# A change to a kernel

A Trainium2 kernel in Tile. Each change is traced through the code before it is run; then its result is given, and at the end why.

## The inputs

From the reference program:

~~~python
D_MODEL = 2048
BATCH = 1
SEQ = 512
DEPTH = 1
SGU_WIDTH = D_MODEL // 2
SGU_CHUNK = 128
SGU_GROUPS = 8
SGU_GROUP_DIM = SGU_WIDTH // SGU_GROUPS
HY_WIDTH = D_MODEL // 2
HY_ORDER = 2
HY_SHORT = 3
HY_EMB = 33
HY_BANDS = (HY_EMB - 1) // 2
HY_FILTER_HIDDEN = 64
HY_DIRS = 2
HY_DECAY_TARGET = 1e-2
HY_FAST_DECAY = 0.3
HY_SLOW_DECAY = 1.5
HY_FILTER_INIT_SCALE = 0.05
N_BRANCHES = 2
D_FF = 4 * D_MODEL
IN_WIDTH = 2 * SGU_WIDTH + (HY_ORDER + 1) * HY_WIDTH + N_BRANCHES * D_MODEL
N_MOD = 6
DEEPNORM_ALPHA = (2.0 * DEPTH) ** 0.25
DEEPNORM_BETA = (8.0 * DEPTH) ** -0.25
LN_EPS = 1e-5
kernel_name = "hybrid_gmlp_hyena_deepnorm_adaln_block"
~~~

The reference program's inputs, by name, type and shape:

~~~text
x: float32 [1, 512, 2048]
c: float32 [1, 2048]
w_ada: float32 [1, 2048, 12288]
b_ada: float32 [1, 12288]
w_in: float32 [1, 2048, 9216]
b_in: float32 [1, 9216]
sgu_ln_g: float32 [1, 1024]
sgu_ln_b: float32 [1, 1024]
sgu_w: float32 [1, 8, 128, 128]
sgu_b: float32 [1, 8, 128]
hy_conv_w: float32 [1, 3, 3072]
hy_conv_b: float32 [1, 3072]
hy_w1: float32 [1, 33, 64]
hy_b1: float32 [1, 64]
hy_w2: float32 [1, 64, 64]
hy_b2: float32 [1, 64]
hy_freq: float32 [1, 64]
hy_w3: float32 [1, 64, 4096]
hy_skip: float32 [1, 2, 1024]
w_branch_a: float32 [1, 1024, 2048]
w_branch_b: float32 [1, 1024, 2048]
w_o: float32 [1, 2048, 2048]
b_o: float32 [1, 2048]
ln1_g: float32 [1, 2048]
ln1_b: float32 [1, 2048]
w_m1: float32 [1, 2048, 8192]
b_m1: float32 [1, 8192]
w_m2: float32 [1, 8192, 2048]
b_m2: float32 [1, 2048]
ln2_g: float32 [1, 2048]
ln2_b: float32 [1, 2048]
~~~

## The kernel

This version passes the check below. Parts that the changes do not touch are left out, as marked.

~~~python
import math
from contextlib import ExitStack
import numpy as np
import concourse.bass as bass
import concourse.tile as tile
from concourse import mybir
from concourse._compat import with_exitstack
from concourse.masks import make_identity
F32 = mybir.dt.float32
F32R = mybir.dt.float32r
AF = mybir.ActivationFunctionType
OP = mybir.AluOpType
PSUM = bass.MemoryType.PSUM
DRAM = bass.MemoryType.DRAM
P = 128
D = 2048
L = 512
KC = D // P
W = 1024
FF = 8192
SLAB = 8
NSLAB = FF // (SLAB * P)
HID = 64
EMB = 33
LN_EPS = 1e-5
ALPHA = 2.0 ** 0.25
N2 = 2 * L
TWO_PI = 2.0 * math.pi
# ... lines 29 to 31 left out
MAGIC = 1.5 * 2.0 ** 23
@with_exitstack
def block_kernel(ctx: ExitStack, tc: tile.TileContext, t):
    nc = tc.nc
    const = ctx.enter_context(tc.tile_pool(name="const", bufs=1))
    heap = ctx.enter_context(tc.tile_pool(name="heap", bufs=39))
    actp = ctx.enter_context(tc.tile_pool(name="actp", bufs=KC))
    wts = ctx.enter_context(tc.tile_pool(name="wts", bufs=3))
    small = ctx.enter_context(tc.tile_pool(name="small", bufs=2))
    dram = ctx.enter_context(tc.tile_pool(name="dram", bufs=1, space=DRAM))
    psum = ctx.enter_context(tc.tile_pool(name="psum", bufs=8, space=PSUM))
    ALL = slice(0, L)
    HALVES = slice(0, L // 2), slice(L // 2, L)
    def slot(name, dt=F32):
        return heap.tile([P, 512], dt, name=name, tag="slot")
    def slot_pair(name):
        return slot(name + "h", F32R), slot(name + "l", F32R)
    def act_pair(kc):
        both = actp.tile([P, 1024], F32R, name=f"act{kc}", tag="act")
        return both[:, 0:512], both[:, 512:1024]
    def bank(name):
        return psum.tile([P, 512], F32, name=name, tag="bank")
    def f32(ap):
        return ap.bitcast(F32)
    def load(dst, src):
        nc.sync.dma_start(dst, src)
        return dst
    def split(src, hi, lo):
        nc.scalar.copy(hi, src)
        nc.vector.tensor_tensor(lo, src, f32(hi), op=OP.subtract)
    def blocks():
        w_in, w_o, w1, w2 = t["w_in"], t["w_o"], t["w_m1"], t["w_m2"]
        for kp in range(8):
            for cg in (4, 5):
                yield w_in, cg, kp
        def groups():
            for cg in (6, 7, 8, 9, 14):
                yield w_in, cg
            for cg in range(4):
                if cg < 3:
                    yield w_in, 15 + cg
                yield t["w_b"], cg
            for cg in (2, 3, 10, 0, 1):
                yield w_in, cg
            for cg in range(4):
                yield t["w_a"], cg
                if cg < 3:
                    yield w_in, 11 + cg
            for cg in (0, 1, 2, 3, 3):
                yield w_o, cg
            for s in range(NSLAB):
                n = SLAB // 4
                if s == 0:
                    yield w1, 0
                for cg in range(n):
                    yield w1, s * n + cg
                for cg in (0, 1, 2, 3) if s < NSLAB - 1 else (0, 1, 2, 3, 3):
                    yield w2, s * 4 + cg
        for w, cg in groups():
            for kp in range(w.shape[1]):
                yield w, cg, kp
    class Weights:
        def __init__(self):
            self.blocks = blocks()
            self.raw, self.ready, self.ahead, self.done = [], [], 1, False
        def load(self):
            w, cg, kp = next(self.blocks, (None, 0, 0))
            if w is None:
                self.done = True
                return
            raw = wts.tile([P, 1024], F32, name="wraw", tag="wraw")
            load(raw, w[cg, kp])
            self.raw.append((raw, (w.name, cg, kp)))
        def prepare(self):
            while self.raw and len(self.ready) <= self.ahead:
                raw, what = self.raw.pop(0)
                hi = wts.tile([P, 1024], F32R, name="whi", tag="whi")
                lo = wts.tile([P, 1024], F32R, name="wlo", tag="wlo")
                split(raw, hi, lo)
                self.ready.append((hi, lo, what))
                self.load()
        def take(self, w, cg, kp):
            self.prepare()
            hi, lo, what = self.ready.pop(0)
            assert what == (w.name, cg, kp), (what, w.name, cg, kp)
            return hi, lo
    weights = Weights()
    background = []
    def dense_steps(out, w, cg, pairs, act, tok=ALL, by_token=False, stages=None, tail=False):
        n = tok.stop - tok.start
        full = [bank(f"d{i}") for i in range(4)]
        out.extend(b[:, :n] for b in full)
        def products(i, kp, hi, lo):
            for j in range(2):
                kc = 2 * kp + j
                ah, al = act[kc]
                first, last = kc == 0, kc == 2 * pairs - 1
                if by_token:
                    s = slice(i * P, (i + 1) * P)
                    c = slice(512 * j, 512 * (j + 1))
                    terms = (ah[:, s], hi[:, c]), (ah[:, s], lo[:, c]), (al[:, s], hi[:, c])
                else:
                    s = slice(512 * j + i * P, 512 * j + (i + 1) * P)
                    terms = (hi[:, s], ah[:, tok]), (hi[:, s], al[:, tok]), (lo[:, s], ah[:, tok])
                for m, (a, b) in enumerate(terms):
                    nc.tensor.matmul(out[i], a, b, start=first and m == 0, stop=last and m == 2)
                if not tail or kp < pairs - 2:
                    yield
        kept = []
        for kp in range(pairs):
            hi, lo = weights.take(w, cg, kp)
            if tail and kp >= pairs - 2:
                kept.append((kp, hi, lo))
                if len(kept) == 2:
                    for i in range(4):
                        for k_ in kept:
                            for _ in products(i, *k_):
                                pass
                        for f in (stages or {}).get("tail", ()) if i == 1 else ():
                            f()
            else:
                live = [products(i, kp, hi, lo) for i in range(4)]
                for _ in range(2):
                    for g in live:
                        next(g)
            for f in (stages or {}).get(kp, ()):
                f()
            if background:
                background.pop(0)()
            yield
    def dense(*args, **kw):
        out = []
        for _ in dense_steps(out, *args, **kw):
            pass
        return out
    def rstd_of(var):
        ve, sd, y, q, r = (small.tile(list(var.shape), F32, name=f"rs{k}", tag=f"rs{k}") for k in range(5))
        nc.vector.tensor_scalar(ve, var, LN_EPS, None, op0=OP.add)
        nc.scalar.activation(sd, ve, AF.Sqrt)
        nc.vector.reciprocal(y, sd)
        nc.vector.tensor_mul(q, y, y)
        nc.vector.tensor_mul(q, q, ve)
        nc.vector.tensor_scalar(q, q, -0.5, 1.5, op0=OP.mult, op1=OP.add)
        nc.vector.tensor_mul(r, y, q)
        return r
    def cload(name, shape):
        return load(const.tile(list(shape), F32, name="c_" + name), t[name])
    hw1 = cload("hw1", (EMB, HID))
    featT = load(slot("featT")[:EMB], t["featT"])
    hcol = cload("hcol", (HID, 3))
    hw2 = cload("hw2", (HID, HID))
    bada = cload("bada", (P, 6, KC))
    cond = const.tile([P, D], F32, name="cond")
    for h in range(4):
        c_ = slice(512 * h, 512 * (h + 1))
        load(cond[:, c_], t["c"][:, c_].broadcast_to([P, 512]))
    ident = const.tile([P, P], F32, name="ident")
    make_identity(nc, ident)
    inv_d = const.tile([P, 1], F32, name="inv_d")
    nc.vector.memset(inv_d, 1.0 / D)
    mean4 = const.tile([P, P], F32, name="mean4")
    nc.vector.memset(mean4, 1.0 / 512.0)
    dots = const.tile([P, 6, KC, 2], F32, name="dots")
    mod = const.tile([P, 6, KC], F32, name="mod")
    class Modulation:
        def __init__(self, order, room=lambda: 0):
            self.order, self.raw, self.room = [(m, kc, h) for m, kc in order for h in range(2)], [], room
        def load(self):
            early = sum(r[0] for r in self.raw)
            more = early < min(self.room(), 8)
            if self.order and (more or len(self.raw) - early < 3):
                m, kc, h = self.order.pop(0)
                if more:
                    raw = actp.tile([P, 1024], F32, name="araw", tag="act")
                else:
                    raw = wts.tile([P, 1024], F32, name="araw", tag="araw")
                load(raw, t["ada"][m, kc, h])
                self.raw.append((more, raw, m, kc, h))
        def step(self):
            _, raw, m, kc, h = self.raw.pop(0)
            nc.vector.scalar_tensor_tensor(raw, raw, 1.0, cond[:, 1024 * h:1024 * (h + 1)], op0=OP.mult,
                                           op1=OP.mult, accum_out=dots[:, m, kc, h:h + 1])
            if len(self.raw) < 8:
                self.load()
    def mod_sum(m, kc):
        nc.vector.tensor_tensor(mod[:, m, kc], dots[:, m, kc, 0], dots[:, m, kc, 1], op=OP.add)
        nc.vector.tensor_tensor(mod[:, m, kc], mod[:, m, kc], bada[:, m, kc], op=OP.add)
    spec = dram.tile([2, 2, 4, 2, P, 512], F32, name="spec")
    hfb = const.tile([HID, 2], F32, name="hfb")
    nc.vector.tensor_scalar(hfb, hcol[:, 0:2], hcol[:, 2:3], None, op0=OP.mult)
    class Sine:
        def __init__(self, w, x, hid, out):
            self.out = out[:HID]
            ps = bank("flt")
            nc.tensor.matmul(ps[:HID], w, x, start=True, stop=True)
            nc.scalar.activation(self.out, ps[:HID], AF.Identity, bias=hfb[:, hid:hid + 1], scale=hcol[:, 2:3])
        def finish(self):
            s, k, x = self.out, slot("sine_k")[:HID], slot("sine_x")[:HID]
            nc.vector.tensor_scalar(k, s, 1.0 / TWO_PI, MAGIC, op0=OP.mult, op1=OP.add)
            for c in (C1, C2, C3):
                nc.vector.tensor_scalar(x, k, -MAGIC, -c, op0=OP.add, op1=OP.mult)
                nc.vector.tensor_tensor(s, s, x, op=OP.add)
            nc.vector.tensor_scalar(s, s, math.pi, -math.pi, op0=OP.min, op1=OP.max)
            nc.scalar.activation(s, s, AF.Sin)
            return s
    def table(name, tiles):
        out = [load(slot(name), t[name][i]) for i in range(tiles)]
        def columns(k):
            return out[k // 4][:, k % 4 * P:(k % 4 + 1) * P]
        return columns
    class Forward:
        def __init__(self, src, cs):
            self.src, self.cs = src, cs
        def minus(self, out, a, b):
            if self.cs:
                nc.vector.scalar_tensor_tensor(out, a, -1.0, b, op0=OP.mult, op1=OP.add)
            else:
                nc.vector.tensor_tensor(out, a, b, op=OP.subtract)
        def even(self):
            ee = bank("f_ee")
            nc.tensor.matmul(ee, fc(4 * self.cs), self.src[0], start=True, stop=True)
            self.e0, self.ea = slot("bf_e0"), slot("bf_ea")
            nc.scalar.copy(self.e0, ee)
            self.eo = bank("f_eo")
            nc.tensor.matmul(self.eo, fc(4 * self.cs + 1), self.src[2], start=True, stop=True)
        def odd(self):
            self.o = []
            for cols in ((2, 3), (6, 8)) if self.cs == 0 else ((6, 7), (2, 9)):
                o = bank("f_o")
                for i, k in enumerate(cols):
                    nc.tensor.matmul(o, fc(k), self.src[2 * i + 1], start=(i == 0), stop=(i == 1))
                self.o.append(o)
        def sums(self, tiles):
            nc.vector.tensor_tensor(self.ea, self.e0, self.eo, op=OP.add)
            self.minus(self.e0, self.e0, self.eo)
            for half, e in enumerate((self.ea, self.e0)):
                o = self.o[half]
                nc.vector.tensor_tensor(tiles[half], e, o, op=OP.add)
                self.minus(tiles[2 + half], e, o)
    PARTS = [(o, hf, cs) for o, hf in ((1, 1), (1, 0), (0, 0), (0, 1)) for cs in range(2)]
    class Filters:
        def __init__(self):
            self.one = Sine(hw1, featT, 0, slot("sine"))
            self.a2 = slot("sine")
            nc.gpsimd.memset(self.a2[HID:], 0.0)
            nc.gpsimd.memset(self.a2[HID:HID + 1, 0:1], 1.0)
            self.src, self.raw, self.stores, self.kept, self.win = [], [], [], {}, []
        def middle(self):
            self.two = Sine(hw2, self.one.finish(), 1, self.a2)
        def ready(self):
            self.two.finish()
            self.a2 = self.a2.rearrange("h (p k) -> h k p", k=4)
        def fetch(self, n):
            o, hf, cs = PARTS[n]
            if cs == 0:
                w = [slot("w3") for _ in range(2)]
                for d in range(2):
                    load(w[d][:HID], t["w3"][o, hf, d])
                both = slot("w3p")
                load(both[HID:HID + 1], t["skip"][o, hf:hf + 1])
                self.raw.append((w, both))
            if n in (0, 2):
                for i in (2, 3) if hf else (0, 1):
                    self.win.append(load(actp.tile([P, 1024], F32, name="win", tag="act"), t["win"][i]))
        def mixed(self, n):
            if n % 2 == 0:
                self.w, self.sum = self.raw.pop(0)
                wf, wb = (w[:HID] for w in self.w)
                nc.gpsimd.tensor_tensor(self.sum[:HID], wf, wb, op=OP.add)
                nc.gpsimd.tensor_tensor(wf, wf, wb, op=OP.subtract)
# ... lines 302 to 314 left out
        def store(self):
            for dst, x in self.stores:
                nc.sync.dma_start(dst, x)
            self.stores = []
# ... lines 319 to 324 left out
            def finish():
                fw.sums(sp)
                if o or hf:
                    self.stores.extend((spec[o, hf, i, cs], sp[i]) for i in range(4))
                else:
                    self.kept[hf, cs] = sp
            return finish
    h1 = []
    def first_input(kc, xt):
        mod_sum(slice(0, 2), kc)
        hi, lo = act_pair(kc)
        sc, sh = mod[:, 1, kc:kc + 1], mod[:, 0, kc:kc + 1]
        nc.scalar.activation(hi, xt, AF.Identity, bias=sh, scale=sc)
        nc.scalar.activation(xt, xt, AF.Identity, bias=sh, scale=sc)
        nc.gpsimd.tensor_tensor(lo, xt, f32(hi), op=OP.subtract)
        h1.append((hi, lo))
# ... lines 341 to 356 left out
    for s_, c_ in zip(silu, quarters):
# ... lines 358 to 363 left out
    for s_, c_ in zip(silu, quarters):
        nc.vector.tensor_tensor(c_, c_, s_, op=OP.mult)
# ... lines 366 to 369 left out
    def x_load():
        if len(xt) < KC:
            xt.append(load(slot("xT"), t["xT"][len(xt)]))
    def x_chunk():
        x_load()
        for _ in range(4):
            ada.step()
        first_input(len(h1), xt[len(h1)])
    x_load()
    fc = table("fwd", 3)
# ... lines 380 to 384 left out
    for n in range(8):
# ... lines 386 to 391 left out
        if n < 6:
            flt.mixed(n + 2)
        sums = flt.transform(n)
        x_chunk()
        if n == 0:
            x_chunk()
        if n < 7:
            flt.store()
        sums()
        if 4 <= n < 7:
            weights.load()
        if n == 6:
            weights.prepare()
    flt.win = []
    ps_v = [], []
    two = [dense_steps(ps, t["w_in"], 4 + i, 8, h1) for i, ps in enumerate(ps_v)]
    yv = []
    for kp in range(8):
        if kp < 7:
            x_chunk()
        for i, group in enumerate(two):
            next(group)
            if kp == 7:
                next(group, None)
                yv.append(short_conv(ps_v[i], 0, i))
        if kp == 1:
            bin_c = cload("bin", (P, 72))
            hcw = cload("hcw", (P, 24, 4))
            cb = const.tile([P, 24], F32, name="cb")
        if kp == 4:
            nc.vector.tensor_tensor(cb, hcw[:, :, 1], bin_c[:, 16:40], op=OP.mult)
            nc.vector.tensor_tensor(cb, cb, hcw[:, :, 3], op=OP.add)
    flt.store()
    weights.ahead = 2
    def to_tokens(src, cl, dst):
        ps = bank("tr")
        for i in range(4):
            nc.tensor.transpose(ps[:, i * P:(i + 1) * P], src[i].rearrange("c (p k) -> c k p", k=4)[:, cl, :], ident)
        x = slot("tok")
        nc.scalar.copy(x, ps)
        dst.append(x)
    class Conv:
        def __init__(self, o, hf):
            self.o, self.hf, self.u, self.c, self.s, self.k = o, hf, [], [], [], []
        def odd(self):
            self.fw = [Forward(self.u, cs) for cs in range(2)]
            got = []
            for cs in range(2):
                one, three, x, y = bank("f_1"), bank("f_3"), slot("odd"), slot("odd")
                nc.tensor.matmul(three, fc(4 * cs + 3), self.u[3], start=True, stop=True)
                nc.scalar.copy(x, three)
                nc.tensor.matmul(one, fc(4 * cs + 2), self.u[1], start=True, stop=True)
                nc.vector.tensor_tensor(y, one, x, op=OP.add)
                nc.vector.tensor_tensor(x, one, x, op=OP.subtract)
                got.append((y, x))
            (ca, sb), (sa, cb) = got
            self.fw[0].o, self.fw[1].o = (ca, cb), (sa, sb)
        def even(self, cs):
            fw, out = self.fw[cs], (self.c, self.s)[cs]
            fw.even()
            out.extend([slot("fw"), slot("fw"), *fw.o])
            fw.sums(out)
        def fetch(self, i):
            if self.o or self.hf:
                self.k.append([load(slot("spec"), spec[self.o, self.hf, i, cs]) for cs in range(2)])
            else:
                self.k.append([flt.kept[self.hf, cs][i] for cs in range(2)])
        def times(self, i):
            ck, sk = self.k[i]
            c_, s_, x = self.c[i], self.s[i], slot("prod")
            nc.vector.tensor_tensor(x, s_, sk, op=OP.mult)
            nc.vector.tensor_tensor(sk, c_, sk, op=OP.mult)
            nc.vector.tensor_tensor(c_, c_, ck, op=OP.mult)
            nc.vector.tensor_tensor(s_, s_, ck, op=OP.mult)
            nc.vector.tensor_tensor(c_, c_, x, op=OP.subtract)
            nc.vector.tensor_tensor(s_, s_, sk, op=OP.add)
        def fold(self, part):
            def both(a, b):
                s = slot("sum")
                nc.vector.tensor_tensor(s, a, b, op=OP.add)
                nc.vector.tensor_tensor(a, a, b, op=OP.subtract)
                return s, a
# ... lines 474 to 487 left out
    COLUMN = 0, 2, 1, 3
    def inverse(y, cl, gate, dst):
        ps = bank("inv")
        for cs in range(2):
            nc.tensor.matmul(ps, ic(4 * cs + COLUMN[cl]), y[cl][cs], start=(cs == 0), stop=(cs == 1))
        nc.vector.tensor_tensor(gate, ps, gate, op=OP.mult)
        dst.append(gate)
    Bp = []
    def inverse_T(conv, i, gate):
        s = slice(i * P, (i + 1) * P)
        ps = bank("inv2")
        for cl in range(4):
            for cs in range(2):
                nc.tensor.matmul(ps[:, cl * P:(cl + 1) * P], conv.y[cl][cs][:, s], ic(4 * cs + COLUMN[cl]),
                                 start=(cs == 0), stop=(cs == 1))
        g = gate.rearrange("c (p k) -> c p k", k=4)
        nc.vector.tensor_tensor(g, ps.rearrange("c (k p) -> c p k", k=4), g, op=OP.mult)
        bh, bl = slot_pair("B")
        split(gate, bh, bl)
        Bp.append((bh, bl))
    def do(f, *args):
        return lambda: f(*args)
    c1, c2 = [Conv(0, hf) for hf in range(2)], [Conv(1, hf) for hf in range(2)]
    xg = [], []
    def into(conv, src):
        return {1: [do(to_tokens, src, cl, conv.u) for cl in range(2)],
                2: [do(to_tokens, src, cl, conv.u) for cl in range(2, 4)],
                3: [do(conv.odd)], 4: [do(conv.even, 0), do(conv.fetch, 0)], 5: [do(conv.even, 1), do(conv.fetch, 1)],
                6: [do(conv.times, 0), do(conv.fetch, 2)], 7: [do(conv.times, 1), do(conv.fetch, 3)]}
    def between(conv):
        return {0: [do(conv.times, 2)], 1: [do(conv.times, 3)], 2: [do(conv.fold, 0)], 3: [do(conv.fold, 1)],
                4: [do(conv.fold, 2)]}
    def out_of(conv, gate, dst, after):
        return {1: [do(to_tokens, gate, cl, dst) for cl in range(2)],
                2: [do(to_tokens, gate, cl, dst) for cl in range(2, 4)],
                3: [lambda: [inverse(conv.y, cl, dst[cl], got) for cl in (0, 2)]],
                4: [lambda: [inverse(conv.y, cl, dst[cl], got) for cl in (1, 3)], lambda: after.u.extend(dst)],
                6: [do(after.odd)], 7: [do(after.even, 0)]}
    def merged(*parts):
        out = {}
        for p_ in parts:
            for k, v in p_.items():
                out.setdefault(k, []).extend(v)
        return out
# ... lines 532 to 534 left out
    ic = table("inv", 2)
    def last(conv):
        return {1: [do(conv.even, 1), do(conv.fetch, 0)], 2: [do(conv.times, 0), do(conv.fetch, 1)],
                3: [do(conv.times, 1), do(conv.fetch, 2)], 4: [do(conv.times, 2), do(conv.fetch, 3)],
                5: [do(conv.times, 3)], 6: [do(conv.fold, 0)], 7: [do(conv.fold, 1), do(conv.fold, 2)]}
    def back(conv, gates, first):
        return {first + i: [do(inverse_T, conv, i, gates[i])] for i in range(4)}
    x20 = short_conv(dense(t["w_in"], 8, 8, h1, stages=merged(
        between(c1[1]), out_of(c1[0], yx0, xg[0], c2[0]))), 2, 0)
    x21 = short_conv(dense(t["w_in"], 9, 8, h1, stages=merged(last(c2[0]), out_of(c1[1], yx1, xg[1], c2[1]))), 2, 1)
    ada = Modulation((m, kc) for m in (2, 4, 3, 5) for kc in range(KC))
    def gate(branch, cg, stages=None):
        ps = dense(t["w_in"], 10 + 4 * branch + cg, 8, h1, stages=stages)
        out = []
        for i in range(4):
            n = 40 + 16 * branch + 4 * cg + i
            s_ = slot("sg")
            nc.scalar.activation(s_, ps[i], AF.Sigmoid, bias=bin_c[:, n:n + 1], scale=1.0)
            out.append(s_)
        return out
# ... lines 555 to 559 left out
    for cg in range(4):
# ... lines 561 to 563 left out
        ps = dense(t["w_b"], cg, 4, Bp)
# ... lines 565 to 568 left out
    mv = const.tile([P, 4, 2], F32, name="mv")
    st = const.tile([P, 4, 2, 6], F32, name="st")
    for hf in range(2):
        bb = load(slot("bvb"), t["b_v"][hf:hf + 1].broadcast_to([P, 512]))
        ps = dense(t["w_in"], 2 + hf, 8, h1, by_token=True)
# ... lines 574 to 580 left out
    def normed():
        for i in range(4):
            nc.vector.bn_aggr(mv[:, i], st[:, i])
        return rstd_of(mv[:, :, 1])
    def norm_rows(hf):
        return [load(slot("sln"), t[n][hf:hf + 1].broadcast_to([P, 512])) for n in ("sgu_g", "sgu_lb")]
    def norm(hf, i):
        (lg, lb), z = ln_rows[hf], zv[i][hf]
        nc.vector.tensor_scalar(z, z, mv[:, i, 0:1], rv[:, i:i + 1], op0=OP.subtract, op1=OP.mult)
        nc.vector.tensor_tensor(z, z, lg, op=OP.mult)
        nc.vector.tensor_tensor(z, z, lb, op=OP.add)
    def rows(hf):
        sgu_rows[hf] = load(slot("sw"), t["sgu_w"][hf]), load(slot("sb"), t["sgu_b"][hf:hf + 1].broadcast_to([P, 512]))
    def spatial(hf, k, out):
        sw, sb = sgu_rows[hf]
        s = slice(k * P, (k + 1) * P)
        ps = bank("mix")
        for i in range(4):
            nc.tensor.matmul(ps[:, i * P:(i + 1) * P], zv[i][hf][:, s], sw[:, s], start=True, stop=True)
        m_ = slot("mixed")
        nc.vector.tensor_tensor(m_.rearrange("c (n q) -> c n q", n=4), ps.rearrange("c (n q) -> c n q", n=4),
                                sb[:, None, s].to_broadcast([P, 4, P]), op=OP.add)
        out.append(m_)
# ... lines 604 to 608 left out
    stages = {1 + i: [do(norm, 0, i)] for i in range(4)}
    stages.update({5: [do(norm, 1, 0)], 6: [do(norm, 1, 1), do(rows, 0)], 7: [do(norm, 1, 2), do(norm, 1, 3)]})
    sg = gate(0, 0, stages)
    for hf in range(2):
        stages = {k: [do(spatial, k // 3, i, mixed[k // 3]) for i in (2 * (k % 3) - 2, 2 * (k % 3) - 1)]
                  for k in (1, 2, 4, 5)} if hf == 0 else {}
        if hf == 0:
            stages[3] = [do(rows, 1)]
        ps = dense(t["w_in"], hf, 8, h1, stages=stages)
        for i in range(4):
            u, n = slot("u"), 4 * hf + i
            nc.scalar.activation(u, ps[i], AF.Gelu, bias=bin_c[:, n:n + 1], scale=1.0)
            nc.vector.tensor_tensor(mixed[hf][i], mixed[hf][i], u, op=OP.mult)
        for u in mixed[hf]:
            Ap.append(slot_pair("A"))
            split(u, *Ap[-1])
    mp = []
    def parts(kc):
        hi, lo = act_pair(kc)
        split(mix[kc], hi, lo)
        mp.append((hi, lo))
    for cg in range(4):
        if cg:
            sg = gate(0, cg)
        ps = dense(t["w_a"], cg, 4, Ap,
                   stages={k: [do(parts, 3 * k + j) for j in range(3)] for k in range(4)} if cg == 3 else None)
        for i in range(4):
            m_ = mix[4 * cg + i]
            nc.vector.tensor_tensor(sg[i], sg[i], ps[i], op=OP.mult)
            nc.vector.tensor_tensor(m_, m_, sg[i], op=OP.add)
    assert not background
    for m in (2, 4, 3, 5):
        mod_sum(m, slice(0, KC))
    for kc in range(12, KC):
        parts(kc)
    class Norm:
        def __init__(self):
            self.s, self.s2, self.shift = slot("ln_s"), slot("ln_s2"), slot("ln_k")
            self.rs, self.mr = slot("ln_r"), slot("ln_m")
        def first(self, chunks):
            tot = slot("ln_t")
            nc.vector.tensor_tensor(tot, chunks[0], chunks[1], op=OP.add)
            for c_ in chunks[2:]:
                nc.vector.tensor_tensor(tot, tot, c_, op=OP.add)
            ps = bank("ln_shift")
            nc.tensor.matmul(ps, mean4, tot, start=True, stop=True)
            nc.scalar.copy(self.shift, ps)
        def shifted(self, c_):
            nc.vector.tensor_tensor(c_, c_, self.shift, op=OP.subtract)
        def add(self, chunks, fresh=False, tok=ALL):
            s, s2 = self.s[:, tok], self.s2[:, tok]
            sq = []
            for c_ in chunks:
                sq.append(s2 if fresh and not sq else slot("ln_sq")[:, tok])
                nc.scalar.activation(sq[-1], c_, AF.Square)
            for i, c_ in enumerate(chunks):
                if fresh and i == 0:
                    nc.gpsimd.tensor_copy(s, c_)
                else:
                    nc.gpsimd.tensor_tensor(s, s, c_, op=OP.add)
                    nc.vector.tensor_tensor(s2, s2, sq[i], op=OP.add)
        def sums(self, tok):
            ps = bank("ln_ps")
            for k, acc in enumerate((self.s, self.s2)):
                for i in range(2):
                    c0 = tok.start + i * P
                    nc.tensor.matmul(ps[:, 2 * k + i:2 * k + i + 1], acc[:, c0:c0 + P], inv_d, start=True, stop=True)
            m = small.tile([P, 4], F32, name="ln_m", tag="ln_m")
            nc.vector.tensor_copy(m, ps[:, 0:4])
            v = small.tile([P, 2], F32, name="ln_v", tag="ln_v")
            nc.vector.tensor_mul(v, m[:, 0:2], m[:, 0:2])
            nc.vector.tensor_tensor(v, m[:, 2:4], v, op=OP.subtract)
            nc.vector.tensor_scalar(v, v, 0.0, None, op0=OP.max)
            r = rstd_of(v)
            nc.vector.scalar_tensor_tensor(m[:, 0:2], m[:, 0:2], -1.0, r, op0=OP.mult, op1=OP.mult)
            self.cols = r, m
        def spread(self, tok):
            ps = bank("ln_b")
            for k, src in enumerate(self.cols):
                for i in range(2):
                    c0 = (2 * k + i) * P
                    nc.tensor.matmul(ps[:, c0:c0 + P], src[:, i:i + 1].to_broadcast([P, P]), ident,
                                     start=True, stop=True)
            nc.scalar.copy(self.rs[:, tok], ps[:, 0:256])
            nc.scalar.copy(self.mr[:, tok], ps[:, 256:512])
        def scale(self, x, tok):
            nc.vector.tensor_tensor(x, x, self.rs[:, tok], op=OP.mult)
        def move(self, x, tok, eng):
            eng.tensor_tensor(x, x, self.mr[:, tok], op=OP.add)
    warm = small.tile([P, 1], F32, name="warm", tag="warm")
    nc.scalar.activation(warm, inv_d, AF.Sqrt)
    cols = cload("cols", (P, 6, KC))
    bm1 = cload("bm1", (P, FF // P))
    b_o, ln1_g, ln1_b, b_m2, ln2_g, ln2_b = (cols[:, i] for i in range(6))
    lnc = const.tile([P, 5, KC], F32, name="lnc")
    gbo, a2, s2, ag, ab = (lnc[:, i] for i in range(5))
    g1, sc2, sh2, g2 = mod[:, 2], mod[:, 4], mod[:, 3], mod[:, 5]
    nc.vector.tensor_mul(gbo, g1, b_o)
    nc.vector.tensor_mul(a2, ln1_g, sc2)
    nc.vector.tensor_mul(s2, ln1_b, sc2)
    nc.vector.tensor_tensor(s2, s2, sh2, op=OP.add)
    nc.vector.tensor_scalar(ag, ln1_g, ALPHA, None, op0=OP.mult)
    nc.vector.tensor_mul(ab, g2, b_m2)
    nc.vector.scalar_tensor_tensor(ab, ln1_b, ALPHA, ab, op0=OP.mult, op1=OP.add)
    r1 = []
    ln1 = Norm()
    def residual_load(cg):
        r1.extend(load(slot("xr"), t["xT"][n]) for n in range(4 * cg, 4 * cg + 4))
    def residual(n):
        nc.scalar.activation(r1[n], r1[n], AF.Identity, bias=gbo[:, n:n + 1], scale=ALPHA)
    def add_to(ln, ps, gate_, cg, count, tok=ALL):
        xs = [r1[n][:, tok] for n in range(4 * cg, 4 * cg + 4)]
        for i, x in enumerate(xs):
            nc.vector.scalar_tensor_tensor(x, ps[i], gate_[:, 4 * cg + i:4 * cg + i + 1], x, op0=OP.mult, op1=OP.add)
        if count:
            ln.add(xs, tok=tok)
    def first_group(ln):
        ln.first(r1[:4])
        for x in r1[:4]:
            ln.shifted(x)
        ln.add(r1[:4], True)
    h2 = []
    def normal_1(k, tok):
        if len(h2) <= k < KC:
            h2.append(act_pair(k))
        j = k - 2
        if j >= 0:
            x = r1[j][:, tok]
            hi, lo = (h[:, tok] for h in h2[j])
            h = slot("h2")[:, tok]
            nc.gpsimd.tensor_scalar(h, x, a2[:, j:j + 1], s2[:, j:j + 1], op0=OP.mult, op1=OP.add)
            nc.scalar.activation(hi, x, AF.Identity, bias=s2[:, j:j + 1], scale=a2[:, j:j + 1])
        if k < KC:
            ln1.scale(r1[k][:, tok], tok)
            ln1.move(r1[k][:, tok], tok, nc.gpsimd)
        if j >= 0:
            nc.vector.tensor_tensor(lo, h, f32(hi), op=OP.subtract)
    def normal_stages(tok, first, k0):
        return {k: [do(normal_1, i, tok) for i in range(k0 + 2 * (k - first), min(k0 + 2 * (k - first) + 2, KC + 2))]
                for k in range(first, 8)}
    for cg in range(4):
        stages = {2: [do(residual, 4 * cg + i) for i in range(4)]}
        if cg == 0:
            stages[0] = [do(residual_load, 0)]
            stages[4] = stages.pop(2)
        if cg < 3:
            stages[5] = [do(residual_load, cg + 1)]
        if cg == 1:
            stages[2] = stages[2] + [do(first_group, ln1)]
        if cg:
            stages[3] = [(lambda n=n: ln1.shifted(r1[n])) for n in range(4 * cg, 4 * cg + 4)]
        if cg < 3:
            add_to(ln1, dense(t["w_o"], cg, 8, mp, stages=stages), g1, cg, cg > 0)
        else:
            add_to(ln1, dense(t["w_o"], 3, 8, mp, HALVES[0], stages=stages, tail=True), g1, 3, True, HALVES[0])
    add_to(ln1, dense(t["w_o"], 3, 8, mp, HALVES[1], stages=merged(
        {2: [do(ln1.sums, HALVES[0])], 3: [do(ln1.spread, HALVES[0])]}, normal_stages(HALVES[0], 4, 0)), tail=True),
           g1, 3, True, HALVES[1])
    def hidden(ps, n0, f, tok=ALL):
        for i in range(4):
            n = n0 + i
            if len(f) <= i + n0 % SLAB:
                f.append(slot_pair("f"))
            fh, fl = (x[:, tok] for x in f[i + n0 % SLAB])
            r = slot("relu")[:, tok]
            nc.scalar.activation(r, ps[i], AF.Relu, bias=bm1[:, n:n + 1], scale=1.0)
            nc.scalar.activation(fh, r, AF.Square)
            nc.vector.tensor_tensor(r, r, r, op=OP.mult)
            nc.vector.tensor_tensor(fl, r, f32(fh), op=OP.subtract)
    def skip_path(k):
        nc.gpsimd.tensor_scalar(r1[k], r1[k], ag[:, k:k + 1], ab[:, k:k + 1], op0=OP.mult, op1=OP.add)
    def normal_2(k, tok):
        if k < KC:
            ln2.scale(r1[k][:, tok], tok)
        if 0 <= k - 1 < KC:
            ln2.move(r1[k - 1][:, tok], tok, nc.vector if k % 3 == 0 else nc.gpsimd)
        if k >= 2:
            x = r1[k - 2][:, tok]
            nc.scalar.activation(x, x, AF.Identity, bias=ln2_b[:, k - 2:k - 1], scale=ln2_g[:, k - 2:k - 1])
            nc.sync.dma_start(t["out"][k - 2][:, tok], x)
    w1, w2 = t["w_m1"], t["w_m2"]
    n1 = SLAB // 4
    for s in range(NSLAB):
        f = []
        for cg in range(n1):
            n0 = s * SLAB + 4 * cg
            if n0 == 0:
                hidden(dense(w1, 0, 8, h2, HALVES[0], stages=merged(
                    normal_stages(HALVES[0], 0, 8), {2: [do(ln1.sums, HALVES[1])], 4: [do(ln1.spread, HALVES[1])]},
                    normal_stages(HALVES[1], 5, 0))), 0, f, HALVES[0])
                hidden(dense(w1, 0, 8, h2, HALVES[1], stages=normal_stages(HALVES[1], 0, 6)), 0, f, HALVES[1])
            else:
                stages = {k: [do(skip_path, 2 * k + j) for j in range(2)] for k in range(8)} if n0 == 4 else None
                hidden(dense(w1, n0 // 4, 8, h2, stages=stages), n0, f)
        if s < NSLAB - 1:
            for cg in range(4):
                add_to(None, dense(w2, 4 * s + cg, SLAB // 2, f), g2, cg, False)
            continue
        ln2 = Norm()
        for cg in range(3):
            stages = {}
            if cg == 1:
                stages = {2: [do(first_group, ln2)], 3: [(lambda n=n: ln2.shifted(r1[n])) for n in range(4, 8)]}
            if cg == 2:
                stages = {k: [(lambda n=n: ln2.shifted(r1[n])) for n in range(8 + 2 * k, 10 + 2 * k)] for k in range(4)}
            add_to(ln2, dense(w2, 4 * s + cg, SLAB // 2, f, stages=stages), g2, cg, cg > 0)
        add_to(ln2, dense(w2, 4 * s + 3, SLAB // 2, f, HALVES[0], tail=True), g2, 3, True, HALVES[0])
        ps = dense(w2, 4 * s + 3, SLAB // 2, f, HALVES[1], tail=True,
                   stages={1: [do(ln2.sums, HALVES[0])], "tail": [do(ln2.spread, HALVES[0])] + [
                       do(normal_2, k, HALVES[0]) for k in range(3)]})
        add_to(ln2, ps, g2, 3, True, HALVES[1])
        for k in range(3, 6):
            normal_2(k, HALVES[0])
        ln2.sums(HALVES[1])
        for k in range(6, 11):
            normal_2(k, HALVES[0])
        ln2.spread(HALVES[1])
        for k in range(11, KC + 2):
            normal_2(k, HALVES[0])
        for k in range(KC + 2):
            normal_2(k, HALVES[1])
def _transforms():
    k, p = np.arange(128), np.arange(128)
    def angles(cl):
        return math.pi * (((2 * k[None, :] + 1) * (4 * p + cl)[:, None]) % (2 * N2)) / N2
    cols = [fn(angles(cl)) for fn in (np.cos, np.sin) for cl in (0, 2, 1, 3)]
    fwd = np.zeros((3, 128, 512), np.float32)
    inv = np.zeros((2, 128, 512), np.float32)
    for i, m in enumerate(cols + [-cols[7], -cols[3]]):
        fwd[i // 4, :, i % 4 * 128:(i % 4 + 1) * 128] = m
        if i < 8:
            inv[i // 4, :, i % 4 * 128:(i % 4 + 1) * 128] = m.T / L
    return fwd, inv
def _features():
    f = np.float32
    tt = np.linspace(0.0, 1.0, L).astype(f)[:, None]
    omega = f(2.0 * math.pi) * np.arange(L, dtype=f)[:, None] / f(L)
    bands = np.linspace(1e-4, (EMB - 1) // 2 - 1, (EMB - 1) // 2).astype(f)[None, :]
    arg = (bands * omega).astype(f)
    feats = np.concatenate([tt, np.cos(arg), -np.sin(arg)], axis=-1).astype(f)
    lo, hi = math.log(1e-2) / 1.5, math.log(1e-2) / 0.3
    deltas = np.abs(np.linspace(lo, hi, W)).astype(f)[None, :]
    win = np.exp((-tt * deltas).astype(f)).astype(f)
    return np.ascontiguousarray(feats.T), win
def _blocks(w, pairs_last=True):
    k, n = w.shape
    a = w.reshape(k // 256, 2, 128, n // 512, 512).transpose(3, 0, 2, 1, 4)
    return np.ascontiguousarray(a).reshape(n // 512, k // 256, 128, 1024)
def _layout(x, c, w_ada, b_ada, w_in, b_in, sgu_ln_g, sgu_ln_b, sgu_w, sgu_b,
            hy_conv_w, hy_conv_b, hy_w1, hy_b1, hy_w2, hy_b2, hy_freq, hy_w3, hy_skip,
            w_branch_a, w_branch_b, w_o, b_o, ln1_g, ln1_b,
            w_m1, b_m1, w_m2, b_m2, ln2_g, ln2_b):
    con = np.ascontiguousarray
    col = lambda v: con(v.reshape(-1, 128).T)
    feats, win = _features()
    fwd, inv = _transforms()
# ... lines 865 to 890 left out
def kernel(**inputs):
# ... lines 892 to 896 left out
    for name, a in arrays.items():
        feed[f"in_{name}"] = a
        t[name] = nc.dram_tensor(f"in_{name}", a.shape, mybir.dt.from_np(a.dtype), kind="ExternalInput").ap()
    t["out"] = nc.dram_tensor("out_0", (KC, 128, L), F32, kind="ExternalOutput").ap()
# ... lines 901 to 906 left out
~~~

## The check

Each version is built for the chip and then run in the instruction-level simulator with its race detector on. The run must end, and the outputs must be finite and agree with the reference within bounds. A version can fail by a data race, a semaphore race, a deadlock, NaN or inf, wrong values, a read of memory that it has not written, or a refusal by the build. The simulator fills memory that was never written with NaN and refuses most reads of bytes that still belong to an earlier tile. Tile gives a tile its slot at its first write; tiles of one tag take their slots in the order in which the code first writes them, while other ready work may be reordered; a deadlock over slots is found when the kernel is built. The race detector takes semaphore waits and drains, with what follows from them, as order. Queue order serves between TensorE's matmuls and transposes, except in the row-tile case below; on another engine it does not order a compute instruction's write after an earlier compute instruction's read, whatever the distance. It also counts as data races, when nothing orders them, two engines on one PSUM bank and 32-partition quadrant, reads included; two matmuls from different row tiles of one tiling mode into one bank and quadrant; and two Pool instructions in which different Q7 cores both read or both write the same 16 partitions, the cores being counted from each operand's start partition. A wait on an engine's compute instruction covers its earlier compute instructions. Most reads of SBUF or PSUM bytes last written under another tensor's name are refused, padding included.

## Change 1, to the kernel above

~~~diff
--- before.py
+++ after.py
@@ -77,7 +77,7 @@
                 yield t["w_a"], cg
                 if cg < 3:
                     yield w_in, 11 + cg
-            for cg in (0, 1, 2, 3, 3):
+            for cg in (0, 1, 2, 3, 2, 3):
                 yield w_o, cg
             for s in range(NSLAB):
                 n = SLAB // 4
@@ -85,7 +85,7 @@
                     yield w1, 0
                 for cg in range(n):
                     yield w1, s * n + cg
-                for cg in (0, 1, 2, 3) if s < NSLAB - 1 else (0, 1, 2, 3, 3):
+                for cg in (0, 1, 2, 3) if s < NSLAB - 1 else (0, 1, 2, 3, 2, 3):
                     yield w2, s * 4 + cg
         for w, cg in groups():
             for kp in range(w.shape[1]):
@@ -166,7 +166,7 @@
         return out
     def rstd_of(var):
         ve, sd, y, q, r = (small.tile(list(var.shape), F32, name=f"rs{k}", tag=f"rs{k}") for k in range(5))
-        nc.vector.tensor_scalar(ve, var, LN_EPS, None, op0=OP.add)
+        nc.vector.tensor_scalar(ve, var, 0.0, LN_EPS, op0=OP.max, op1=OP.add)
         nc.scalar.activation(sd, ve, AF.Sqrt)
         nc.vector.reciprocal(y, sd)
         nc.vector.tensor_mul(q, y, y)
@@ -226,11 +226,11 @@
             nc.tensor.matmul(ps[:HID], w, x, start=True, stop=True)
             nc.scalar.activation(self.out, ps[:HID], AF.Identity, bias=hfb[:, hid:hid + 1], scale=hcol[:, 2:3])
         def finish(self):
-            s, k, x = self.out, slot("sine_k")[:HID], slot("sine_x")[:HID]
+            s, k = self.out, slot("sine_k")[:HID]
             nc.vector.tensor_scalar(k, s, 1.0 / TWO_PI, MAGIC, op0=OP.mult, op1=OP.add)
+            nc.vector.tensor_scalar(k, k, -MAGIC, None, op0=OP.add)
             for c in (C1, C2, C3):
-                nc.vector.tensor_scalar(x, k, -MAGIC, -c, op0=OP.add, op1=OP.mult)
-                nc.vector.tensor_tensor(s, s, x, op=OP.add)
+                nc.vector.scalar_tensor_tensor(s, k, -c, s, op0=OP.mult, op1=OP.add)
             nc.vector.tensor_scalar(s, s, math.pi, -math.pi, op0=OP.min, op1=OP.max)
             nc.scalar.activation(s, s, AF.Sin)
             return s
@@ -403,11 +403,13 @@
         if n == 6:
             weights.prepare()
     flt.win = []
+    weights.ahead = 2
     ps_v = [], []
     two = [dense_steps(ps, t["w_in"], 4 + i, 8, h1) for i, ps in enumerate(ps_v)]
     yv = []
     for kp in range(8):
         if kp < 7:
+            weights.prepare()
             x_chunk()
         for i, group in enumerate(two):
             next(group)
@@ -422,7 +424,6 @@
             nc.vector.tensor_tensor(cb, hcw[:, :, 1], bin_c[:, 16:40], op=OP.mult)
             nc.vector.tensor_tensor(cb, cb, hcw[:, :, 3], op=OP.add)
     flt.store()
-    weights.ahead = 2
     def to_tokens(src, cl, dst):
         ps = bank("tr")
         for i in range(4):
@@ -645,6 +646,7 @@
         def __init__(self):
             self.s, self.s2, self.shift = slot("ln_s"), slot("ln_s2"), slot("ln_k")
             self.rs, self.mr = slot("ln_r"), slot("ln_m")
+            self.rest = []
         def first(self, chunks):
             tot = slot("ln_t")
             nc.vector.tensor_tensor(tot, chunks[0], chunks[1], op=OP.add)
@@ -667,20 +669,27 @@
                 else:
                     nc.gpsimd.tensor_tensor(s, s, c_, op=OP.add)
                     nc.vector.tensor_tensor(s2, s2, sq[i], op=OP.add)
+        def add_last(self, chunks, tok):
+            for c_ in chunks:
+                sq = slot("ln_sq")[:, tok]
+                nc.scalar.activation(sq, c_, AF.Square)
+                self.rest.append((c_, sq))
         def sums(self, tok):
             ps = bank("ln_ps")
             for k, acc in enumerate((self.s, self.s2)):
                 for i in range(2):
                     c0 = tok.start + i * P
-                    nc.tensor.matmul(ps[:, 2 * k + i:2 * k + i + 1], acc[:, c0:c0 + P], inv_d, start=True, stop=True)
-            m = small.tile([P, 4], F32, name="ln_m", tag="ln_m")
-            nc.vector.tensor_copy(m, ps[:, 0:4])
-            v = small.tile([P, 2], F32, name="ln_v", tag="ln_v")
-            nc.vector.tensor_mul(v, m[:, 0:2], m[:, 0:2])
-            nc.vector.tensor_tensor(v, m[:, 2:4], v, op=OP.subtract)
-            nc.vector.tensor_scalar(v, v, 0.0, None, op0=OP.max)
+                    parts = [acc[:, c0:c0 + P]] + [x[k][:, i * P:(i + 1) * P] for x in self.rest]
+                    for j, x in enumerate(parts):
+                        nc.tensor.matmul(ps[:, 2 * k + i:2 * k + i + 1], x, inv_d, start=(j == 0),
+                                         stop=(j == len(parts) - 1))
+            self.rest = []
+            v, m = (small.tile([P, 2], F32, name=f"ln_{k}", tag=f"ln_{k}") for k in "vm")
+            nc.vector.tensor_copy(m, ps[:, 0:2])
+            nc.vector.tensor_mul(v, m, m)
+            nc.vector.tensor_tensor(v, ps[:, 2:4], v, op=OP.subtract)
             r = rstd_of(v)
-            nc.vector.scalar_tensor_tensor(m[:, 0:2], m[:, 0:2], -1.0, r, op0=OP.mult, op1=OP.mult)
+            nc.vector.scalar_tensor_tensor(m, m, -1.0, r, op0=OP.mult, op1=OP.mult)
             self.cols = r, m
         def spread(self, tok):
             ps = bank("ln_b")
@@ -716,11 +725,13 @@
         r1.extend(load(slot("xr"), t["xT"][n]) for n in range(4 * cg, 4 * cg + 4))
     def residual(n):
         nc.scalar.activation(r1[n], r1[n], AF.Identity, bias=gbo[:, n:n + 1], scale=ALPHA)
-    def add_to(ln, ps, gate_, cg, count, tok=ALL):
+    def add_to(ln, ps, gate_, cg, count, tok=ALL, last=False):
         xs = [r1[n][:, tok] for n in range(4 * cg, 4 * cg + 4)]
         for i, x in enumerate(xs):
             nc.vector.scalar_tensor_tensor(x, ps[i], gate_[:, 4 * cg + i:4 * cg + i + 1], x, op0=OP.mult, op1=OP.add)
-        if count:
+        if last:
+            ln.add_last(xs, tok)
+        elif count:
             ln.add(xs, tok=tok)
     def first_group(ln):
         ln.first(r1[:4])
@@ -729,41 +740,47 @@
         ln.add(r1[:4], True)
     h2 = []
     def normal_1(k, tok):
-        if len(h2) <= k < KC:
+        ln1.scale(r1[k][:, tok], tok)
+        ln1.move(r1[k][:, tok], tok, nc.gpsimd)
+    def second_input(k, tok):
+        if k == len(h2):
             h2.append(act_pair(k))
-        j = k - 2
-        if j >= 0:
-            x = r1[j][:, tok]
-            hi, lo = (h[:, tok] for h in h2[j])
-            h = slot("h2")[:, tok]
-            nc.gpsimd.tensor_scalar(h, x, a2[:, j:j + 1], s2[:, j:j + 1], op0=OP.mult, op1=OP.add)
-            nc.scalar.activation(hi, x, AF.Identity, bias=s2[:, j:j + 1], scale=a2[:, j:j + 1])
+        x = r1[k][:, tok]
+        hi, lo = (h[:, tok] for h in h2[k])
+        h = slot("h2")[:, tok]
+        nc.gpsimd.tensor_scalar(h, x, a2[:, k:k + 1], s2[:, k:k + 1], op0=OP.mult, op1=OP.add)
+        nc.scalar.activation(hi, x, AF.Identity, bias=s2[:, k:k + 1], scale=a2[:, k:k + 1])
+        nc.vector.tensor_tensor(lo, h, f32(hi), op=OP.subtract)
+    def normal_both(k, tok):
         if k < KC:
-            ln1.scale(r1[k][:, tok], tok)
-            ln1.move(r1[k][:, tok], tok, nc.gpsimd)
-        if j >= 0:
-            nc.vector.tensor_tensor(lo, h, f32(hi), op=OP.subtract)
-    def normal_stages(tok, first, k0):
-        return {k: [do(normal_1, i, tok) for i in range(k0 + 2 * (k - first), min(k0 + 2 * (k - first) + 2, KC + 2))]
-                for k in range(first, 8)}
-    for cg in range(4):
-        stages = {2: [do(residual, 4 * cg + i) for i in range(4)]}
-        if cg == 0:
-            stages[0] = [do(residual_load, 0)]
-            stages[4] = stages.pop(2)
-        if cg < 3:
-            stages[5] = [do(residual_load, cg + 1)]
-        if cg == 1:
-            stages[2] = stages[2] + [do(first_group, ln1)]
-        if cg:
-            stages[3] = [(lambda n=n: ln1.shifted(r1[n])) for n in range(4 * cg, 4 * cg + 4)]
-        if cg < 3:
-            add_to(ln1, dense(t["w_o"], cg, 8, mp, stages=stages), g1, cg, cg > 0)
-        else:
-            add_to(ln1, dense(t["w_o"], 3, 8, mp, HALVES[0], stages=stages, tail=True), g1, 3, True, HALVES[0])
-    add_to(ln1, dense(t["w_o"], 3, 8, mp, HALVES[1], stages=merged(
-        {2: [do(ln1.sums, HALVES[0])], 3: [do(ln1.spread, HALVES[0])]}, normal_stages(HALVES[0], 4, 0)), tail=True),
-           g1, 3, True, HALVES[1])
+            normal_1(k, tok)
+        if k >= 2:
+            second_input(k - 2, tok)
+    def spread_over(step, tok, first, k0=0, k1=KC, n=2):
+        return {first + i // n: [do(step, k0 + j, tok) for j in range(i, min(i + n, k1 - k0))]
+                for i in range(0, min(k1 - k0, n * (8 - first)), n)}
+    def prepare(cg, k):
+        return {k: [do(residual, 4 * cg + i) for i in range(4)],
+                k + 1: [do(ln1.shifted, r1[4 * cg + i]) for i in range(4)] if cg else []}
+    w_o = t["w_o"]
+    residual_load(0)
+    add_to(ln1, dense(w_o, 0, 8, mp, stages=merged(prepare(0, 4), {5: [do(residual_load, 1)]})), g1, 0, False)
+    add_to(ln1, dense(w_o, 1, 8, mp, stages=merged(
+        {1: [do(first_group, ln1)]}, prepare(1, 2), {5: [do(residual_load, 2)]})), g1, 1, True)
+    tok_0, tok_1 = HALVES
+    for tok in HALVES:
+        for cg in (2, 3):
+            stages = {}
+            if tok is tok_0:
+                stages = prepare(cg, 2)
+                if cg == 2:
+                    stages[5] = [do(residual_load, 3)]
+            elif cg == 2:
+                stages = merged({1: [do(ln1.sums, tok_0)], 2: [do(ln1.spread, tok_0)]},
+                                spread_over(normal_1, tok_0, 3, n=4))
+            else:
+                stages = spread_over(second_input, tok_0, 1)
+            add_to(ln1, dense(w_o, cg, 8, mp, tok, stages=stages, tail=cg == 3), g1, cg, True, tok)
     def hidden(ps, n0, f, tok=ALL):
         for i in range(4):
             n = n0 + i
@@ -793,10 +810,10 @@
         for cg in range(n1):
             n0 = s * SLAB + 4 * cg
             if n0 == 0:
-                hidden(dense(w1, 0, 8, h2, HALVES[0], stages=merged(
-                    normal_stages(HALVES[0], 0, 8), {2: [do(ln1.sums, HALVES[1])], 4: [do(ln1.spread, HALVES[1])]},
-                    normal_stages(HALVES[1], 5, 0))), 0, f, HALVES[0])
-                hidden(dense(w1, 0, 8, h2, HALVES[1], stages=normal_stages(HALVES[1], 0, 6)), 0, f, HALVES[1])
+                hidden(dense(w1, 0, 8, h2, tok_0, stages=merged(
+                    {0: [do(second_input, k, tok_0) for k in (14, 15)], 1: [do(ln1.sums, tok_1)],
+                     2: [do(ln1.spread, tok_1)]}, spread_over(normal_both, tok_1, 3))), 0, f, tok_0)
+                hidden(dense(w1, 0, 8, h2, tok_1, stages=spread_over(normal_both, tok_1, 0, 10, KC + 2)), 0, f, tok_1)
             else:
                 stages = {k: [do(skip_path, 2 * k + j) for j in range(2)] for k in range(8)} if n0 == 4 else None
                 hidden(dense(w1, n0 // 4, 8, h2, stages=stages), n0, f)
@@ -805,28 +822,22 @@
                 add_to(None, dense(w2, 4 * s + cg, SLAB // 2, f), g2, cg, False)
             continue
         ln2 = Norm()
-        for cg in range(3):
-            stages = {}
-            if cg == 1:
-                stages = {2: [do(first_group, ln2)], 3: [(lambda n=n: ln2.shifted(r1[n])) for n in range(4, 8)]}
-            if cg == 2:
-                stages = {k: [(lambda n=n: ln2.shifted(r1[n])) for n in range(8 + 2 * k, 10 + 2 * k)] for k in range(4)}
-            add_to(ln2, dense(w2, 4 * s + cg, SLAB // 2, f, stages=stages), g2, cg, cg > 0)
-        add_to(ln2, dense(w2, 4 * s + 3, SLAB // 2, f, HALVES[0], tail=True), g2, 3, True, HALVES[0])
-        ps = dense(w2, 4 * s + 3, SLAB // 2, f, HALVES[1], tail=True,
-                   stages={1: [do(ln2.sums, HALVES[0])], "tail": [do(ln2.spread, HALVES[0])] + [
-                       do(normal_2, k, HALVES[0]) for k in range(3)]})
-        add_to(ln2, ps, g2, 3, True, HALVES[1])
-        for k in range(3, 6):
-            normal_2(k, HALVES[0])
-        ln2.sums(HALVES[1])
-        for k in range(6, 11):
-            normal_2(k, HALVES[0])
-        ln2.spread(HALVES[1])
-        for k in range(11, KC + 2):
-            normal_2(k, HALVES[0])
+        def part(cg, tok=ALL, stages=None, last=False):
+            ps = dense(w2, 4 * s + cg, SLAB // 2, f, tok, stages=stages, tail=cg == 3)
+            add_to(ln2, ps, g2, cg, cg > 0, tok, last)
+        def shift(*cgs):
+            return [do(ln2.shifted, r1[n]) for cg in cgs for n in range(4 * cg, 4 * cg + 4)]
+        early, late = HALVES
+        part(0)
+        part(1, stages={2: [do(first_group, ln2)], 3: shift(1)})
+        part(2, early, {0: shift(2), 2: shift(3)})
+        part(3, early)
+        part(2, late, {1: [do(ln2.sums, early)], 3: [do(ln2.spread, early)] + [do(normal_2, k, early) for k in range(2)]})
+        part(3, late, {k: [do(normal_2, i, early) for i in range(4 * k + 2, 4 * k + 6)] for k in range(4)}, True)
+        ln2.sums(late)
+        ln2.spread(late)
         for k in range(KC + 2):
-            normal_2(k, HALVES[1])
+            normal_2(k, late)
 def _transforms():
     k, p = np.arange(128), np.arange(128)
     def angles(cl):
~~~

### Trace

1. Hunks in order.
 - `groups()`: `w_o` and last-slab `w2` orders become 0,1,2,3,2,3.
 - `rstd_of`: clamp and epsilon in one `tensor_scalar`.
 - `Sine.finish`: drops slot `sine_x`, uses `scalar_tensor_tensor`.
 - `weights.ahead = 2` is set earlier, and `prepare()` is called in the kp loop (tags `whi`, `wlo`, `wraw`).
 - `Norm`: `rest`, `add_last`, `sums` with accumulating matmuls in bank `ln_ps`; `ln_m` is now [P,2].
 - `add_to`: gains `last`.
 - `normal_1` is split into `normal_1`, `second_input`, `normal_both` and `spread_over`; `prepare(cg,k)` and a new `w_o` loop follow.
 - First `w1` dense pair: new stages.
 - Last slab: `part`, `shift`, halves for groups 2 and 3.

2. Do the block streams still match the takes? `w_o` is taken as 0, 1, then for `tok_0` 2,3 and for `tok_1` 2,3. `w2` is taken as `part(0)`, `part(1)`, `part(2, early)`, `part(3, early)`, `part(2, late)`, `part(3, late)`. Both match, so the `assert what ==` in `take` holds. `w1` block 0 still comes twice.

3. Sine. The old code formed (k-MAGIC)*(-c) and added it to s. The new one stores k-MAGIC, an exact small integer, then computes k*(-c)+s, with the same roundings. Both SBUF inputs start at partition 0, so no two-quadrant case arises. k is written by the first `tensor_scalar`. One slot fewer is used.

4. Weights, three slots per tag. At n=6, three raws are loaded and `prepare()` with ahead 1 makes 2 ready. At kp=0 the new `prepare()` makes a third. Group 0 takes (2 left) and its matmuls are traced. Group 1's take makes tile 4, in the slot of (4,0), whose readers are already traced. At kp=1 `prepare()` makes tile 5, in the slot of (5,0), also already read. A middle kp repeats this. At kp=7 there is no explicit `prepare`; `take` makes its own with the slot of (5,6). None of those matmuls needs anything from the new split: kp=1 needs `h1[2]`, `h1[3]`, produced long before. No slot cycle here.

5. Tail with ahead 2. At kp=7 of a tail dense, kept tile 6, tile 7 and two ready tiles make four against three slots. The fourth split waits for tile 6's matmuls. Those need tiles 6 and 7, activations and banks, all first written earlier, and no later ACT or Vector work. The wait resolves once those matmuls are scheduled. The tail count for `w_o` and `w2` is two each, with the same structure.

6. `r1` indices. `prepare(cg,k)` evaluates `r1[4 * cg + i]` at once. `prepare(0,4)` skips it through `if cg else []`. `prepare(1,2)` is built after dense 0, whose stage 5 loaded tiles 4..7. `prepare(2,2)` is built after dense 1 loaded 8..11, and `prepare(3,2)` after group 2 of `tok_0` loaded 12..15. No IndexError.

7. LN1 statistics. Group 0 enters by `first_group` at stage 1 of group 1, after `add_to` of group 0. Group 1 is residual at stage 2, shifted at 3, added whole. Groups 2 and 3 are shifted once, over all tokens, in the `tok_0` pass, then counted per half. `sums(tok_0)` comes at stage 1 of group 2 of `tok_1`, after both early adds. `tok_1` sums come in the `w1` dense, after both late adds. Each chunk and half is counted once.

8. Stage ranges. `spread_over(normal_1, tok_0, 3, n=4)` steps i=0,4,8,12, keys 3..6, k 0..15. `spread_over(second_input, tok_0, 1)` has min(16,14), keys 1..7, k 0..13; 14 and 15 run at stage 0 of `w1`, before kp=7 reads them. `normal_both` from stage 3 covers k 0..9, making late inputs 0..7. The next dense runs 10..17 at stages 0..3, making 8,9 before kp=4 and 14,15 at stage 3, before kp=7. All writes are traced before reads.

9. Is `act` able to deadlock? 16 slots hold `mp`. In group 3 of `tok_1`, the final reader, stage 1 writes `h2[0]`, `h2[1]` with `mp[0..3]` already read. Stage 6 precedes the tail matmuls and reaches `h2[11]`, needing 12 slots: `mp[0..11]` were read by kp 0..5. Exactly enough. Stage 7 runs after the kept matmuls and takes two more. `k == len(h2)` appends in order and does not fire for `tok_1`.

10. `sums` in PSUM. Each column's chain is `start` at j=0 and then accumulates; the next column starts only after it ends. The Trainium skill's page on PSUM says `first_mm` clears bits over the whole bank, not data, so finished columns survive and no open group is cut. With `rest` holding 4 pairs, a chain is 5 matmuls. The slices `x[k][:, i * P:(i + 1) * P]` lie within 256 columns of an already half-sliced AP. Operands are fp32. `v` takes one PSUM input; the page's limit of one is kept. `m` copies columns 0:2, all written.

11. LN2. `shift(1)` comes at stage 3 of `part(1)`, `shift(2)` and `shift(3)` at stages 0 and 2 of `part(2, early)`, before those adds. Early statistics complete after `part(3, early)`, and `sums(early)` follows with empty `rest`. Late: groups 0..2 are in `s`, `s2`, and group 3 is in `rest`; `add_last` does not also call `add`. `normal_2` early covers 0,1 then 4k+2..4k+5, giving 2..17. Late runs 0..17. Every output half is stored once. Early normalisation touches other columns than the late adds.

12. Heap, 39 slots. At `part(2, late)`'s add: r1 16, f 16, s, s2, rs, mr 4, making 36 since `shift` is dead. Four `ln_sq` want four slots and three are free. The fourth waits for `s2 += sq[0]`, which is ready without it. In `add_last` four squares stay until `sums(late)`, but f's 16 slots are freed by matmuls traced before. No cycle. The `tok_0` early phase has f absent.

13. Banks. A dense holds 4, the previous one's 4 are freed by the reads traced right after it (such as `add_to`'s on Vector or `hidden`'s Relu on ACT), and `ln_ps` and `ln_b` wait only on such reads or on the reads of their own banks. Those readers precede them in trace.

14. Left-out `short_conv`, `transform` and `fold` are untouched; nothing is assumed of them beyond that. Pool sizes grow nowhere; `ln_m` shrinks.

15. Weighing: no step led to a fault. The tightest place is `second_input` at stage 6 of the tailed group 3 of `tok_1`, closed by kp 0..5 having read `mp[0..11]`. The riskiest new access is the `rest` matmul read of late r1 columns, closed by `part(3, late, ..., True)` running before `sums(late)` and by scaling coming after. The forecast is a pass, with residual risk in slot scheduling.

Verdict before the run: it passes the check (chance of passing: 88 in 100).

### Result

The version passed the check.

## Why change 1 passed

A near version deadlocked:

~~~text
DeadlockException: Deadlock detected!
Tile act0_9197 (needed by I-9236, InstActivation from kernel.py::751) is waiting for a slot of tag 'act' of pool 'actp' (bufs=16); all of that tag's slots are held by act0_7745, act10_7865, act11_7868, act12_7887, act13_7890, act14_7893, act15_7896, act1_7748, act2_7751, act3_7784, act4_7787, act5_7790, act6_7823, act7_7826, act8_7829, act9_7862.
Tile wraw_9251 (needed by I-9252, InstDMACopy from kernel.py::57) is waiting for a slot of tag 'wraw' (without tag= or offset=, a tile's tag is its name) of pool 'wts' (bufs=3); all of that tag's slots are held by wraw_9134, wraw_9171, wraw_9207.
[cut]
~~~

From that version to this one (the hunks that bear on the fault; one other is left out):

~~~diff
--- before.py
+++ after.py
@@ -741,21 +741,23 @@
     h2 = []
     def normal_1(k, tok):
-        if len(h2) <= k < KC:
+        ln1.scale(r1[k][:, tok], tok)
+        ln1.move(r1[k][:, tok], tok, nc.gpsimd)
+    def second_input(k, tok):
+        if k == len(h2):
             h2.append(act_pair(k))
-        j = k - 2
-        if j >= 0:
-            x = r1[j][:, tok]
-            hi, lo = (h[:, tok] for h in h2[j])
-            h = slot("h2")[:, tok]
-            nc.gpsimd.tensor_scalar(h, x, a2[:, j:j + 1], s2[:, j:j + 1], op0=OP.mult, op1=OP.add)
-            nc.scalar.activation(hi, x, AF.Identity, bias=s2[:, j:j + 1], scale=a2[:, j:j + 1])
+        x = r1[k][:, tok]
+        hi, lo = (h[:, tok] for h in h2[k])
+        h = slot("h2")[:, tok]
+        nc.gpsimd.tensor_scalar(h, x, a2[:, k:k + 1], s2[:, k:k + 1], op0=OP.mult, op1=OP.add)
+        nc.scalar.activation(hi, x, AF.Identity, bias=s2[:, k:k + 1], scale=a2[:, k:k + 1])
+        nc.vector.tensor_tensor(lo, h, f32(hi), op=OP.subtract)
+    def normal_both(k, tok):
         if k < KC:
-            ln1.scale(r1[k][:, tok], tok)
-            ln1.move(r1[k][:, tok], tok, nc.gpsimd)
-        if j >= 0:
-            nc.vector.tensor_tensor(lo, h, f32(hi), op=OP.subtract)
-    def normal_stages(tok, first, k0):
-        return {k: [do(normal_1, i, tok) for i in range(k0 + 2 * (k - first), min(k0 + 2 * (k - first) + 2, KC + 2))]
-                for k in range(first, 8)}
+            normal_1(k, tok)
+        if k >= 2:
+            second_input(k - 2, tok)
+    def spread_over(step, tok, first, k0=0, k1=KC, n=2):
+        return {first + i // n: [do(step, k0 + j, tok) for j in range(i, min(i + n, k1 - k0))]
+                for i in range(0, min(k1 - k0, n * (8 - first)), n)}
     def prepare(cg, k):
         return {k: [do(residual, 4 * cg + i) for i in range(4)],
@@ -766,16 +768,17 @@
     add_to(ln1, dense(w_o, 1, 8, mp, stages=merged(
         {1: [do(first_group, ln1)]}, prepare(1, 2), {5: [do(residual_load, 2)]})), g1, 1, True)
+    tok_0, tok_1 = HALVES
     for tok in HALVES:
         for cg in (2, 3):
             stages = {}
-            if tok is HALVES[0]:
+            if tok is tok_0:
                 stages = prepare(cg, 2)
                 if cg == 2:
                     stages[5] = [do(residual_load, 3)]
             elif cg == 2:
-                stages = {1: [do(ln1.sums, HALVES[0])], 2: [do(ln1.spread, HALVES[0])], 3: []}
-                stages = merged(stages, normal_stages(HALVES[0], 3, 0))
+                stages = merged({1: [do(ln1.sums, tok_0)], 2: [do(ln1.spread, tok_0)]},
+                                spread_over(normal_1, tok_0, 3, n=4))
             else:
-                stages = normal_stages(HALVES[0], 0, 10)
+                stages = spread_over(second_input, tok_0, 1)
             add_to(ln1, dense(w_o, cg, 8, mp, tok, stages=stages, tail=cg == 3), g1, cg, True, tok)
     def hidden(ps, n0, f, tok=ALL):
~~~

The `act` tag has 16 slots, `bufs=KC`, and after `parts` all 16 hold `mp`. Every `w_o` group reads all of `mp`, the last being group 3 of `tok_1`. So an `h2` tile must not be written before that group has read the `mp` tile whose slot it takes.

The near version ran `normal_stages(HALVES[0], 3, 0)` inside group 2 of `tok_1`. At stage 4, k=2 gives j=0, and `nc.scalar.activation(hi, ...)` first writes `h2[0]`. The message names this: `act0_9197`, needed by an `InstActivation`, with `act0_7745` to `act15_7896` holding every slot. Group 3's matmuls, which would free `mp[0]`, need weights whose `nc.scalar.copy` in `split` is traced later. The full `wraw` tag fits that; the rest of the cycle is cut, so this link is likely.

This version puts only `normal_1`, which writes in place in `r1`, into group 2. `spread_over(second_input, tok_0, 1)` starts in group 3: at stage s it has written 2s `h2` tiles, and `mp[0..2s+1]` have been read up to stage 5. At stage 6 it needs 12 slots and 12 are read; at stage 7 it needs 14 and the kept matmuls have read all 16. That a slot is taken at first write comes from the checker's description, and the message names the earlier tiles that hold the slots.

On a chip. No chip run of this version is shown, and a pass in the simulator leaves that open.

The trace in hindsight. Step 9 decided it: it names group 3 of `tok_1` as `mp`'s final reader and counts 12 `h2` tiles against `mp[0..11]` at stage 6. Recounted, stage 1 needs 2 slots with 4 read, and stage 7 needs 14 with 16 read. Other counts also hold: four weight tiles against three slots in step 5, keys 3..6 and k 0..13 in step 8, chains of 5 matmuls in step 10, 36 heap slots in step 12. The pass settles the slot-scheduling doubt of step 15 for the build, including steps 5 and 12. Step 14 names left-out code and rests nothing on it.

To carry over. When work that first writes tiles of a full tag is moved earlier between dense groups, find the last group that still reads the old tiles, and count at each stage the slots wanted against the old tiles already read, tail-kept blocks included.
